# A change to a kernel

A Trainium2 kernel in Tile. Each change is traced through the code before it is run; then its result is given, and at the end why.

## The inputs

From the reference program:

~~~python
D_MODEL = 1024
BATCH = 1
SEQ = 1024
DEPTH = 1
DEC_BATCH = 8
DEC_SEQ = 1
PAST_LEN = 8192
PAGE_SIZE = 128
N_HEADS = 8
HEAD_K = D_MODEL // N_HEADS
HEAD_V = D_MODEL // N_HEADS
D_HGRN = N_HEADS * HEAD_K
D_CONV = D_MODEL
CONV_W = 3
N_META = 16
CHUNK = 32
EPS = 1e-6
SPLIT_WIDTHS = (D_HGRN, D_HGRN, N_HEADS * HEAD_V, N_HEADS * HEAD_V,
                D_CONV, D_CONV, D_CONV, D_CONV, D_MODEL, D_MODEL)
D_IN = sum(SPLIT_WIDTHS)
kernel_name = "hgrn2_shortconv_gated_hybrid_step"
_drawn_inputs = setup_inputs
def setup_inputs(seed: int = 0) -> dict:
    key = jax.random.key(seed)
    ks = jax.random.split(key, 16)
    f32 = jnp.float32
    nrm = lambda k, s, sc: jax.random.normal(k, s, f32) * sc
    return {
        "x_prompt": nrm(ks[0], (BATCH, SEQ, D_MODEL), 1.0),
        "x_sample": nrm(ks[1], (DEC_BATCH, DEC_SEQ, D_MODEL), 1.0),
        "state_hgrn": nrm(ks[2], (DEPTH, DEC_BATCH, N_HEADS, HEAD_K, HEAD_V), 0.5),
        "state_conv": nrm(ks[3], (DEPTH, DEC_BATCH, CONV_W - 1, D_CONV), 0.5),
        "meta_tokens": nrm(ks[4], (N_META, D_MODEL), 1.0),
        "w_in": nrm(ks[5], (DEPTH, D_MODEL, D_IN), D_MODEL ** -0.5),
        "norm_pre": 1.0 + nrm(ks[6], (DEPTH, D_MODEL), 0.02),
        "norm_post": 1.0 + nrm(ks[7], (DEPTH, D_MODEL), 0.02),
        "lb_logits": nrm(ks[8], (DEPTH + 1, D_HGRN), 0.5),
        "hgrn_norm": 1.0 + nrm(ks[9], (DEPTH, HEAD_V), 0.02),
        "conv_w": nrm(ks[10], (DEPTH, CONV_W, D_CONV), CONV_W ** -0.5),
        "w_a": nrm(ks[11], (DEPTH, N_HEADS * HEAD_V, D_MODEL), (N_HEADS * HEAD_V) ** -0.5),
        "w_b": nrm(ks[12], (DEPTH, D_CONV, D_MODEL), D_CONV ** -0.5),
        "w_o": nrm(ks[13], (DEPTH, D_MODEL, D_MODEL), D_MODEL ** -0.5),
    }
def setup_inputs(seed=0):
    import zlib
    import numpy as np
    out = dict(_drawn_inputs(seed))
    spreads = {}
    factors = {'norm_post': 11.742, 'hgrn_norm': 12.387}
    for name, (base, spread) in spreads.items():
        noise = np.random.default_rng([zlib.crc32(name.encode()), seed]).standard_normal(out[name].shape)
        drawn = base * np.exp(spread * noise) if base else spread * noise
        out[name] = __import__('jax').numpy.asarray(drawn.astype(out[name].dtype))
    for name, factor in factors.items():
        out[name] = (out[name] * factor).astype(out[name].dtype)
    return out
~~~

## The kernel

This version passes the check below. Parts that the changes do not touch are left out, as marked.

~~~python
from contextlib import ExitStack
import concourse.bass as bass
import concourse.tile as tile
from concourse import mybir
from concourse.masks import make_identity
from concourse._compat import with_exitstack
F32 = mybir.dt.float32
F32R = mybir.dt.float32r
I32 = mybir.dt.int32
U8 = mybir.dt.uint8
AF = mybir.ActivationFunctionType
ALU = mybir.AluOpType
EPS = 1e-6
HL = 524
HY = 516
NX = 2 * HL
NY = 2 * HY
def cap(t, off, dims):
    a = t[:]
    return bass.AP(a.tensor, a.offset + off, ap=[list(a.ap[0])] + [list(d) for d in dims])
@with_exitstack
def hybrid_step(ctx: ExitStack, tc: tile.TileContext,
# ... lines 23 to 27 left out
    const = ctx.enter_context(tc.tile_pool(name="const", bufs=1))
    sb = ctx.enter_context(tc.tile_pool(name="sb", bufs=1))
    kept = ctx.enter_context(tc.tile_pool(name="kept", bufs=1, space=bass.MemoryType.DRAM))
    psg = ctx.enter_context(tc.tile_pool(name="psg", bufs=2, space=bass.MemoryType.PSUM))
    psh = ctx.enter_context(tc.tile_pool(name="psh", bufs=4, space=bass.MemoryType.PSUM))
    xp = x_prompt[0]
    xs = x_sample.rearrange("b s d -> (b s) d")
    def abank():
        return psg.tile([128, 512], F32, name="ga", tag="ga")
    def bbank():
        return psg.tile([128, 512], F32, name="gb", tag="gb")
    def hbank():
        return psh.tile([128, 512], F32, name="h", tag="h")
    BUFS = {"x": 2, "zs": 2, "w": 3, "wq": 5, "sm": 2, "cs": 2, "sc": 2, "st": 5}
    def slot(tag, n=NX, dt=F32):
        return sb.tile([128, n], dt, name=tag, tag=tag, bufs=BUFS.get(tag, 1))
    ident = const.tile([128, 128], F32, name="ident")
    make_identity(nc, ident)
    ones_r = const.tile([128, 128], F32R, name="ones_r")
# ... lines 47 to 50 left out
    half = const.tile([128, 8], F32, name="half")
    pool.memset(half, -0.5)
    smpv = const.tile([128, 8, 4, 8], F32, name="smpv")
    smpz = const.tile([128, 64], F32, name="smpz")
    cx = const.tile([128, 272], F32, name="cx")
    def rsqrt(out, ms):
        rows, n = ms.shape[0], ms.shape[1]
        pool.tensor_scalar(out=out, in0=ms, scalar1=EPS, scalar2=None, op0=ALU.add)
        pool.tensor_tensor(out=out, in0=out, in1=half[0:rows, 0:n], op=ALU.pow)
    def small(n):
        return slot("st", n)
    def split(src, hi, lo, eng=None):
        act.copy(hi, src)
        (eng or vec).tensor_tensor(out=lo, in0=src, in1=hi.bitcast(F32), op=ALU.subtract)
    def load_quarter(src, kk):
        raw = slot("wq", HL)[:, 0:512]
        sync.dma_start(raw.rearrange("p (k c) -> p k c", k=4),
                       src[512 * kk:512 * kk + 512].rearrange("(k p) c -> p k c", p=128))
        return raw
    def weight(src, hi="w", lo="w", eng=None, places=None):
        raws = [load_quarter(src, kk) for kk in range(2)]
        hi, lo = places or (slot(hi, 1024, F32R), slot(lo, 1024, F32R))
        for kk in range(2):
            split(raws[kk], hi[:, 512 * kk:512 * kk + 512], lo[:, 512 * kk:512 * kk + 512], eng)
        return hi, lo
    def sec_of(sec, m):
        c0 = 1024 * sec + 128 * m
        return w_in[0][:, c0:c0 + 128]
    def mm3(pt, wh, wl, xh, xl, first, last, onto=False):
        pe.matmul(pt, wh, xh, start=first, stop=False, skip_group_check=onto)
        pe.matmul(pt, wh, xl, start=False, stop=False, skip_group_check=onto)
        pe.matmul(pt, wl, xh, start=False, stop=last, skip_group_check=onto)
    def factor(j):
        return slot(f"s{j}h", 4 * HL, F32R), slot(f"s{j}l", 4 * HL, F32R)
    def at(b, k):
        return tuple(p[:, HL * k:HL * k + HL] for p in b)
    def whole(h, l, out):
        pool.tensor_tensor(out=out, in0=h.bitcast(F32), in1=l.bitcast(F32), op=ALU.add)
    def drain(g):
        for _ in g:
            pass
    def weave(main, n_main, side, weights):
        total, due, k = float(sum(weights)), 0.0, 0
        for i in range(n_main):
            next(main, None)
            while k < len(weights) and due + 0.5 * weights[k] <= (i + 1) * total / n_main:
                due += weights[k]
                k += 1
                next(side, None)
        drain(side)
    def chunks_of(n):
        return (0, 256), (256, n - 256)
    CH_Y = tuple((h, c0, n) for h in range(2) for c0, n in chunks_of(HY))
    ordered = ExitStack()
    ordered.enter_context(tc.manual_schedule())
    b11, b21, t2, b12, t3, t4, b22 = (factor(j) for j in range(7))
    NT = ("u", "a", "s", "ee", "kt", "v", "x", "zs")
    norm = {}
    rows_of = const.tile([128, 4], I32, name="rows_of")
    pool.iota(rows_of, pattern=[[256, 4]], base=255, channel_multiplier=-1)
    wpre, scratch = slot("x", 1024), slot("zs", 1024)
    def load_chunk(c):
        xt = norm[c] = slot(NT[c], 1024)
        if c % 2:
            pool.indirect_dma_start(xt[:, 0:1024], None, xp,
                                    bass.IndirectOffsetOnAxis(ap=rows_of[:, c // 2:c // 2 + 1], axis=0))
        else:
            sync.dma_start(xt[:, 0:1024], xp[128 * c:128 * c + 128, :])
    scale = {}
    def square(c, rows=128):
        ms, rs = small(1), small(1)
        act.activation(out=scratch[0:rows], in_=norm[c][0:rows, 0:1024], func=AF.Square, scale=1.0 / 32.0,
                       accum_out=ms[0:rows])
        rsqrt(rs[0:rows], ms[0:rows])
        scale[c] = rs
    def normalise(c, rows=128):
        xt = norm[c][0:rows, 0:1024]
        vec.scalar_tensor_tensor(out=xt, in0=xt, scalar=scale[c][0:rows, 0:1], in1=wpre[0:rows],
                                 op0=ALU.mult, op1=ALU.mult)
    turned_ = {}
    def turn(c, kk):
        pt = turned_[c, kk] = hbank()
        for k in range(4):
            pe.transpose(pt[:, 128 * k:128 * k + 128], norm[c][:, 512 * kk + 128 * k:512 * kk + 128 * k + 128], ident)
    def turn_high(c, kk, to):
        here = [[HL, 4], [1, 128]]
        act.copy(cap(to[0], 128 * (c // 2), here), cap(turned_[c, kk], 0, [[128, 4], [1, 128]]))
    def turn_low(c, kk, to):
        here = [[HL, 4], [1, 128]]
        vec.tensor_tensor(out=cap(to[1], 128 * (c // 2), here), in0=cap(turned_.pop((c, kk)), 0, [[128, 4], [1, 128]]),
                          in1=cap(to[0], 128 * (c // 2), here).bitcast(F32), op=ALU.subtract)
    def turns(c):
        for kk in range(2):
            turn(c, kk)
    def highs(c):
        for kk in range(2):
            turn_high(c, kk, ((b11, b12), (b21, b22))[kk][c % 2])
    def lows(c):
        for kk in range(2):
            turn_low(c, kk, ((b11, b12), (b21, b22))[kk][c % 2])
    def block(c, kk):
        return norm[c][:, 512 * kk:512 * kk + 512]
    def less(out, a, b, eng):
        eng.tensor_tensor(out=out, in0=a, in1=b, op=ALU.subtract)
    def sums12(i):
        c = 2 * i
        less(block(c + 1, 0), block(c + 1, 0), block(c, 0), vec)
        less(block(c + 1, 1), block(c + 1, 1), block(c + 1, 0), vec)
    def sums34(i):
        c = 2 * i
        less(block(c, 0), block(c + 1, 1), block(c, 0), pool)
        less(block(c, 1), block(c, 1), block(c + 1, 1), pool)
    def load_small():
        xt = norm["s"] = slot("k", 1024)
        sync.dma_start(xt[0:16, 0:1024], meta_tokens)
        sync.dma_start(xt[16:24, 0:1024], xs)
    def turn_small():
        pts = [hbank(), hbank()]
        for kk in range(2):
            for k in range(4):
                c0 = 512 * kk + 128 * k
                pe.transpose(pts[kk][:, 24 * k:24 * k + 24], norm["s"][0:24, c0:c0 + 128], ident[0:24, 0:24])
        B = slot("cs", 192)
        for kk, pt in enumerate(pts):
            act.copy(cap(B, 96 * kk, [[12, 4], [48, 2], [1, 4]]), cap(pt, 16, [[24, 4], [4, 2], [1, 4]]))
            act.copy(cap(B, 96 * kk + 4, [[12, 4], [48, 2], [1, 8]]), cap(pt, 15, [[24, 4], [-8, 2], [-1, 8]]))
        return [B[:, 48 * i:48 * i + 48] for i in range(4)]
    def small_parts(src, to):
        here = [[HL, 4], [1, 12]]
        split(src.rearrange("p (k c) -> p k c", k=4), cap(to[0], 512, here), cap(to[1], 512, here))
    def comp(t, base, blocks, b, B):
        return cap(t, base, [[2 * B, blocks], [b, 2], [1, B]])
    tiles = [{} for _ in range(8)]
    vd = [kept.tile([8, 128], F32, name=f"vd{m}", tag=f"vd{m}") for m in range(8)]
    later = []
    def flush():
        todo, later[:] = later[:], []
        for f in todo:
            f()
    def of_head(m, t, h, c0, n):
        if t not in tiles[m]:
            tiles[m][t] = slot(t)
        return tiles[m][t][:, HL * h + c0:HL * h + c0 + n]
    def added(pt, s, out=None):
        if s is None:
            return pt
        out = s if out is None else out
        vec.tensor_tensor(out=out, in0=pt, in1=s, op=ALU.add)
        return out
    def sigmoid(y, n, out=None):
        sg = slot("cs", HL - 256)[:, 0:n] if out is None else out
        act.activation(out=sg, in_=y, func=AF.Sigmoid)
        return sg
    def silu(y, n, use):
        def first():
            sg = sigmoid(y, n)
            later.append(lambda: use(sg))
        later.append(first)
    def i_out(m, h, c0, n, pt, s):
        out = of_head(m, "it", h, c0, n)
        if s is None:
            act.copy(out, pt)
        else:
            added(pt, s, out)
    def f_out(m, h, c0, n, pt, s):
        out = of_head(m, "f", h, c0, n)
        y = added(pt, s, out)
        def gate():
            sigmoid(y, n, out)
            act.activation(out=out, in_=out, func=AF.Identity, scale=omlb[:, m:m + 1], bias=lb[:, m:m + 1])
        later.append(gate)
    def q_out(m, h, c0, n, pt, s):
        out = of_head(m, "x", h, c0, n)
        y = added(pt, s)
        silu(y, n, lambda sg: vec.tensor_tensor(out=out, in0=y, in1=sg, op=ALU.mult))
    def z_out(m, h, c0, n, pt, s):
        out = of_head(m, "zs", h, c0, n)
        y = added(pt, s)
        silu(y, n, lambda sg: vec.scalar_tensor_tensor(out=out, in0=y, scalar=hnorm, in1=sg, op0=ALU.mult, op1=ALU.mult))
    W_HG = [2.6, 1.7, 1.7, 1.8, 1.4, 1.2, 1.9, 1.7, 1.9] + [2.2, 1.3] * 5 + [1.2, 1.2] + [0.6, 0.8, 0.8, 0.8, 1.9, 1.9, 1.2, 1.2, 0.8, 1.2, 1.2]
    def hgrn(m):
        X, F, iT, ZS = (tiles[m][t] for t in ("x", "f", "it", "zs"))
        K = slot("k")
        act.activation(out=K, in_=F, func=AF.Copy, scale=-1.0, bias=1.0)
        V = slot("v", 1024)
        def turned(src, to, g):
            pt = hbank()
            for j in range(4):
                c0 = HL * g + 128 * j
                pe.transpose(pt[:, 128 * j:128 * j + 128], src[:, c0:c0 + 128], ident)
            act.copy(to[:, 512 * g:512 * g + 512], pt)
        for g in range(2):
            turned(iT, V, g)
        ex = slot("ex", 24)
        pool.tensor_copy(cap(ex, 0, [[12, 2], [1, 12]]), cap(iT, 512, [[HL, 2], [1, 12]]))
        yield
        both = [[HL, 2], [1, 512]]
        kms = slot("u", 1024)
        vec.tensor_tensor(out=cap(kms, 0, [[512, 2], [1, 512]]), in0=cap(K, 0, both), in1=cap(X, 0, both), op=ALU.mult)
        yield
        dh, dl = slot("kt", 1024, F32R), slot("s", 1024, F32R)
        act.copy(dh[:, 0:1024], kms[:, 0:1024])
        vec.tensor_tensor(out=cap(X, 0, both), in0=cap(X, 0, both), in1=cap(F, 0, both), op=ALU.mult)
        yield
        vec.tensor_tensor(out=dl[:, 0:1024], in0=kms[:, 0:1024], in1=dh[:, 0:1024].bitcast(F32), op=ALU.subtract)
        pt = hbank()
        pe.transpose(pt[0:24, 0:128], ex, ident)
        vms = slot("vms", 128)
        act.copy(vms[0:24], pt[0:24, 0:128])
        sync.dma_start(vd[m][0:4], vms[0:4])
        sync.dma_start(vd[m][4:8], vms[12:16])
        for i, t in enumerate((F, X, ZS)):
            pool.tensor_copy(cap(smpv, 32 * m + 8 * i, [[4, 2], [1, 4]]), cap(t, 512, [[HL, 2], [1, 4]]))
        yield
        vec.tensor_tensor(out=comp(kms, 0, 256, 1, 1), in0=comp(K, 0, 256, HL + 1, 1), in1=comp(X, 1, 256, HL - 1, 1),
                          op=ALU.mult)
        parts = slot("ee", 1024, F32R)
        ph, pl = parts[:, 0:512], parts[:, 512:1024]
        act.copy(ph, kms[:, 0:512])
        yield
        vec.tensor_tensor(out=pl, in0=kms[:, 0:512], in1=ph.bitcast(F32), op=ALU.subtract)
        A = slot("a", 1024)
        pts = [hbank(), hbank()]
        for g, pt in enumerate(pts):
            pe.matmul(pt, ones_r, dh[:, 512 * g:512 * g + 512], start=True, stop=False)
            pe.matmul(pt, ones_r, dl[:, 512 * g:512 * g + 512], start=False, stop=True)
        yield
        for g, pt in enumerate(pts):
            vec.tensor_tensor(out=cap(A, 512 * g, [[128, 4], [1, 128]]), in0=cap(pt, 0, [[128, 4], [1, 128]]),
                              in1=cap(ident, 0, [[0, 4], [1, 128]]), op=ALU.mult)
        got = hbank()
        pe.matmul(got, ones_r, ph, start=True, stop=False)
        pe.matmul(got, ones_r, pl, start=False, stop=True)
        yield
        def meta_keys():
# ... lines 286 to 297 left out
            pool.tensor_tensor(out=kv, in0=kv, in1=cap(em, 12, [[0, 8]]), op=ALU.mult)
        ee = slot("ee", 1024)
        kmt, S0 = ee[0:24, 0:128], ee[:, 128:256]
        ke = slot("ke", 24)
        def place_scores(l, pt):
            B = 1 << l
            nb = 512 // (2 * B)
            if l < 5:
                vec.copy_predicated(comp(A, B, nb, 512 - B, B),
                                    bass.AP(masks[:].tensor, masks[:].offset + 512 * l,
                                            ap=[list(masks[:].ap[0]), [2 * B, nb], [B, 2], [1, B]]),
                                    comp(pt, 0, nb, B, B))
                return
            for r in range(128 // B):
                ps, cols = slice(B * r, B * r + B), [[128, 4], [1, B]]
                off, base = B * (r - r % 2), (512 if r % 2 else B)
                part = lambda t, o: bass.AP(t.tensor, t.offset + o, ap=[list(t.ap[0])] + cols)
                act.copy(part(A[ps], base + off), part(pt[ps], B * r))
        eb, eo = F, 0
        for l in range(7):
            B = 1 << l
            nb = 512 // (2 * B)
            hb = 512 // B if l else HL
            kc = comp(K, 0, nb, HL + B, B)
            xc = comp(X, B, nb, HL - B, B)
            last = got
            if l:
                got = hbank()
                for j in range(4):
                    pe.matmul(got[:, 128 * j:128 * j + 128], kms[:, ko + 128 * j:ko + 128 * j + 128],
                              comp(X, 128 * j + B, nb // 4, HL - B, B), start=True, stop=True)
            vec.tensor_tensor(out=kc, in0=kc, in1=cap(eb, eo + 1, [[2, nb], [hb - 1, 2], [0, B]]), op=ALU.mult)
            if l:
                place_scores(l - 1, last)
            yield
            if l < 6:
                ko = 512 * ((l + 1) % 2)
                act.copy(comp(kms, ko, nb // 2, 2 * B, 2 * B), comp(K, 0, nb // 2, HL + 2 * B, 2 * B))
            vec.tensor_tensor(out=xc, in0=xc, in1=cap(eb, eo, [[2, nb], [hb + 1, 2], [0, B]]), op=ALU.mult)
            no = 1024 - 1024 // B
            vec.tensor_tensor(out=cap(ee, no, [[nb, 2], [1, nb]]), in0=cap(eb, eo, [[hb, 2], [2, nb]]),
                              in1=cap(eb, eo + 1, [[hb, 2], [2, nb]]), op=ALU.mult)
            eb, eo = ee, no
            if l == 0:
                meta_keys()
                pool.memset(cap(ke, 0, [[12, 2], [1, 4]]), 0.0)
                pool.tensor_copy(cap(ke, 4, [[12, 2], [1, 8]]), cap(K, 516, [[HL, 2], [1, 8]]))
            if l == 4:
                pt = hbank()
                pe.transpose(pt[0:24, 0:128], ke, ident)
                act.copy(kmt, pt[0:24, 0:128])
            if l == 6:
                pt = hbank()
                pe.matmul(pt[:, 0:128], kmt, vms[0:24], start=True, stop=True)
                act.copy(S0, pt[:, 0:128])
            yield
        KT = slot("kt", 1024)
        place_scores(6, got)
        yield
        turned(K, KT, 0)
        yield
        turned(K, KT, 1)
        yield
        S = slot("s", 1024)
        prev = S0
        states = [prev]
        onb = slot("u", 1024)
        def new_states(g):
            pt = hbank()
            for j in range(4):
                t = 4 * g + j
                i = 4 * (t % 2) + t // 2
                pe.matmul(pt[:, 128 * j:128 * j + 128], KT[:, 128 * i:128 * i + 128], V[:, 128 * i:128 * i + 128],
                          start=True, stop=True)
            return pt
        def chain(g, pt):
            nonlocal prev
            for j in range(4):
                t = 4 * g + j
                i = 4 * (t % 2) + t // 2
                cur = S[:, 128 * t:128 * t + 128]
                vec.scalar_tensor_tensor(out=cur, in0=prev, scalar=eb[:, eo + i:eo + i + 1],
                                         in1=pt[:, 128 * j:128 * j + 128], op0=ALU.mult, op1=ALU.add)
                prev = cur
                states.append(prev)
        def read_half(g):
            pt = hbank()
            for j in range(4):
                t = 4 * g + j
                c = 512 * (t % 2) + 128 * (t // 2)
                o = pt[:, 128 * j:128 * j + 128]
                pe.matmul(o, A[:, c:c + 128], V[:, c:c + 128], start=True, stop=False)
                cx_ = HL * (t % 2) + 128 * (t // 2)
                pe.matmul(o, X[:, cx_:cx_ + 128], states[t], start=False, stop=True)
            ms = small(4)
            for j in range(4):
                act.activation(out=onb[:, 512 * g + 128 * j:512 * g + 128 * j + 128],
                               in_=pt[:, 128 * j:128 * j + 128], func=AF.Square,
                               scale=128.0 ** -0.5, accum_out=ms[:, j:j + 1])
            rs = small(4)
            rsqrt(rs, ms)
            return pt, rs
        def scaled(g, pt, rs):
            vec.tensor_tensor(out=cap(onb, 512 * g, [[128, 4], [1, 128]]), in0=cap(pt, 0, [[128, 4], [1, 128]]),
                              in1=cap(rs, 0, [[1, 4], [0, 128]]), op=ALU.mult)
        def back(g):
            pt = hbank()
            for j in range(4):
                pe.transpose(pt[:, 128 * j:128 * j + 128], onb[:, 512 * g + 128 * j:512 * g + 128 * j + 128], ident)
            return pt
        def gated(g, pt):
            z = cap(ZS, 256 * g, [[128, 2], [HL, 2], [1, 128]])
            vec.tensor_tensor(out=z, in0=cap(pt, 0, [[256, 2], [128, 2], [1, 128]]), in1=z, op=ALU.mult)
        p0 = new_states(0)
        yield
        chain(0, p0)
        p1 = new_states(1)
        yield
        chain(1, p1)
        r0 = read_half(0)
        yield
        sync.dma_start(hgrn_p_out[0, 0, m], S[:, 896:1024])
        scaled(0, *r0)
        r1 = read_half(1)
        yield
        scaled(1, *r1)
        yield
        b0 = back(0)
        yield
        gated(0, b0)
        b1 = back(1)
        yield
        gated(1, b1)
        for h in range(2):
            sync.dma_start(oz_d[m][:, HY * h:HY * h + HY], ZS[:, HL * h:HL * h + HY])
        yield
    def spilled(name):
        return [kept.tile([128, NY], F32, name=f"{name}{m}", tag=f"{name}{m}") for m in range(8)]
    oz_d, ob_d, ga_d, gb_d = (spilled(n) for n in ("oz", "ob", "ga", "gb"))
    def strassen(pairs, tail):
        raws, sums, ops = {}, {}, {}
        def after(j, c, c0, n, o, of_c, held, evac, end):
            cols = slice(c0, c0 + n)
            if j in (0, 2, 4):
                act.copy(held[j][:, cols], o)
            if j == 1:
                evac(0, 0, c0, n, o, held[0][:, cols])
            if j == 4:
                later.append(lambda: evac(1, 1, c0, n, of_c[:, 0:n], held[4][:, cols]))
            if j == 5:
                evac(1, 0, c0, n, o, None)
            if j == 6:
                evac(0, 1, c0, n, o, held[2][:, cols])
                if c:
                    end()
        def load(p, r, kk):
            if p < len(pairs):
                raws[p, r, kk] = load_quarter(pairs[p][0][r], kk)
        def add(p):
            if p < len(pairs):
                a11, a21, a22 = raws[p, 0, 0], raws[p, 1, 0], raws[p, 1, 1]
                s2, s3 = sums[p] = [slot("sm", 512)[:, 0:512] for _ in range(2)]
                pool.tensor_tensor(out=s3, in0=a11, in1=a21, op=ALU.subtract)
                pool.tensor_tensor(out=a21, in0=a21, in1=a22, op=ALU.add)
                pool.tensor_tensor(out=s2, in0=a21, in1=a11, op=ALU.subtract)
        def source(i):
            p, j = divmod(i, 7)
            s2, s3 = sums.get(p, (None, None))
            if j == 6:
                return s2
            return (raws[p, 0, 0], raws[p, 0, 1], s2, raws[p, 1, 0], s3, raws[p, 1, 1])[j] if j != 2 else s2
        def high(i):
            if i < 7 * len(pairs):
                w = ops[i] = slot("w", 1024, F32R)
                act.copy(w[:, 0:512], source(i))
        def low(i):
            p, j = divmod(i, 7)
            if i < 7 * len(pairs):
                w = ops[i]
                (pool if j in pairs[p][2] else vec).tensor_tensor(
                    out=w[:, 512:1024], in0=source(i), in1=w[:, 0:512].bitcast(F32), op=ALU.subtract)
                if j == 2:
                    s2 = sums[p][0]
                    pool.tensor_tensor(out=s2, in0=raws[p, 0, 1], in1=s2, op=ALU.subtract)
        for r, kk in ((0, 0), (0, 1), (1, 0), (1, 1)):
            load(0, r, kk)
        for i in range(2):
            high(i)
            low(i)
        add(0)
        yield
        for p, (_, chunks, _, evac, end) in enumerate(pairs):
            spare = p % 2 and p >= FREE_H
            pa, pb = [hbank() if spare else abank() for _ in range(2)], [bbank(), bbank()]
            held = {}
            for j in range(7):
                i = 7 * p + j
                if j == 0:
                    load(p + 1, 0, 0)
                    load(p + 1, 0, 1)
                if j in (1, 2):
                    load(p + 1, 1, j - 1)
                if j == 3:
                    pc = [bbank(), bbank()]
                w = ops.pop(i)
                dst = (pa, pb, pa, pc, pa, pa, pc)[j] if j > 2 else (pa, pb, pa)[j]
                onto = j in (2, 4, 5, 6)
                if j in (0, 2, 4):
                    held[j] = slot("sc", HL)
                for c, ((c0, n), pt) in enumerate(zip(chunks, dst)):
                    o = pt[:, 0:n]
                    for k in range(4):
                        xh, xl = at(factors[j], k)
                        mm3(o, w[:, 128 * k:128 * k + 128], w[:, 512 + 128 * k:640 + 128 * k],
                            xh[:, c0:c0 + n], xl[:, c0:c0 + n], k == 0 and not onto, k == 3, onto)
                    flush()
                    (low if c else high)(i + 2)
                    if j == 4 and c:
                        add(p + 1)
                    later.append(lambda a=(j, c, c0, n, o, pc[c] if j > 2 else None, held, evac, end): after(*a))
                    if c and p == len(pairs) - 1 and j in tail:
                        tail[j]()
                    yield
        while later:
            flush()
    def head_pairs(m):
        def pair(secs, outs, n):
            return (tuple(sec_of(x, m) for x in secs), chunks_of(n), () if m else (1, 3, 5),
                    lambda r, h, c0, w, pt, s: outs[r](m, h, c0, w, pt, s), lambda: None)
        return [pair((2, 1), (i_out, f_out), HL), pair((0, 3), (q_out, z_out), HY)]
    NEW = 128
    conv = {}
    def u_pair(m):
        got = []
        def u_out(h, c0, n, a):
            C, U = got
            b = C[:, HL * h + c0:HL * h + c0 + n]
            eng = pool if h else vec
            j = c0 // 128
            cols = lambda v, o, dims: bass.AP(v.tensor, v.offset + o, ap=[list(v.ap[0])] + dims)
            eng.tensor_tensor(out=cap(U, (520 if h else 2) + 130 * j, [[130, 2], [1, 128]]),
                              in0=cols(a, 0, [[128, 2], [1, 128]]), in1=cols(b, 0, [[128, 2], [1, 128]]), op=ALU.mult)
            if n > 256:
                eng.tensor_tensor(out=U[:, 1040 + 6 * h:1046 + 6 * h], in0=a[:, 256:262], in1=b[:, 256:262], op=ALU.mult)
        def evac(r, h, c0, n, pt, s):
            if not got:
                got.extend((slot("it"), slot("x", 1052)))
            C = got[0]
            if r == h:
                vec.tensor_tensor(out=C[:, HL * h + c0:HL * h + c0 + n], in0=pt, in1=s, op=ALU.add)
            elif s is None:
                u_out(h, c0, n, pt)
            else:
                vec.tensor_tensor(out=s, in0=pt, in1=s, op=ALU.add)
                u_out(h, c0, n, s)
        def end():
            U = got[1]
# ... lines 555 to 561 left out
            T = conv[m] = slot("zs", NY)
            def taps(h):
                d4 = [[130, 4], [1, 128]]
                o4 = cap(T, HY * h, [[128, 4], [1, 128]])
                sh = (520 + 2, 520 + 1, 520) if h else (0, 1, 2)
                act.activation(out=o4, in_=cap(U, sh[0], d4), func=AF.Copy, scale=tap(0, m))
                for j in (1, 2):
                    vec.scalar_tensor_tensor(out=o4, in0=cap(U, sh[j], d4), scalar=tap(j, m), in1=o4,
                                             op0=ALU.mult, op1=ALU.add)
            def sample_taps():
                ts = cap(T, 512, [[HY, 2], [1, 4]])
                past = lambda r: cap(cx, 16 * m + r, [[8, 2], [2, 4]])
                vec.tensor_scalar(out=ts, in0=past(0), scalar1=tap(0, m), scalar2=None, op0=ALU.mult)
                vec.scalar_tensor_tensor(out=ts, in0=past(1), scalar=tap(1, m), in1=ts, op0=ALU.mult, op1=ALU.add)
                vec.scalar_tensor_tensor(out=ts, in0=cap(U, 1040, smp), scalar=tap(2, m), in1=ts,
                                         op0=ALU.mult, op1=ALU.add)
            later.append(lambda: (taps(0), later.append(lambda: (taps(1), sample_taps()))))
        return (sec_of(5, m), sec_of(6, m)), chunks_of(518), (), evac, end
    def b_pair(m):
        def evac(r, h, c0, n, pt, s):
            t = conv[m][:, HY * h + c0:HY * h + c0 + n]
            y = added(pt, s)
            if r == 0:
                vec.tensor_tensor(out=t, in0=t, in1=y, op=ALU.mult)
            else:
                def rest(sg):
                    vec.tensor_tensor(out=sg, in0=y, in1=sg, op=ALU.mult)
                    vec.tensor_tensor(out=t, in0=t, in1=sg, op=ALU.mult)
                silu(y, n, rest)
        def end():
            later.append(lambda: later.append(lambda: later.append(
                lambda: sync.dma_start(ob_d[m], conv[m][:, 0:NY]))))
        return (sec_of(4, m), sec_of(7, m)), chunks_of(HY), (), evac, end
    def gate_pair(sec, m, dst):
        def evac(r, h, c0, n, pt, s):
            y = added(pt, s)
            def gate():
                out = slot("cs", HL - 256)[:, 0:n] if s is None else s
                sigmoid(y, n, out)
                sync.dma_start(dst[m + r][:, HY * h + c0:HY * h + c0 + n], out)
            later.append(gate)
        return (sec_of(sec, m), sec_of(sec, m + 1)), chunks_of(HY), (), evac, lambda: None
    def context_out():
        for g in range(2):
            pt = hbank()
            for j in range(4):
                c = NEW + 18 * (4 * g + j)
                pe.transpose(pt[0:18, 128 * j:128 * j + 128], cx[:, c:c + 18], ident)
            nct = slot("sm", 512)
            act.copy(nct[0:18], pt[0:18])
            sync.dma_start(conv_p_out[0, 0][:, 512 * g:512 * g + 512], nct[0:2])
            sync.dma_start(conv_s_out[0].rearrange("b j d -> (b j) d")[:, 512 * g:512 * g + 512], nct[2:18])
    def sample_state(m):
        sin, vb = slot(("a", "u")[m % 2], 1024), slot(("ee", "v")[m % 2], 1024)
        sync.dma_start(sin.rearrange("p (b v) -> p b v", b=8), state_hgrn[0, :, m].rearrange("b k v -> k b v"))
        vda = vd[m][:]
        sync.dma_start(vb.rearrange("p (b v) -> p b v", b=8),
                       bass.AP(vda.tensor, vda.offset, ap=[[0, 128], [128, 8], [1, 128]]))
        return sin, vb
    N_SAMPLE = 11
    def sample_steps():
        loaded = sample_state(0)
        for m in range(8):
            f, q, z, kk = (cap(smpv, 32 * m + 8 * i, [[1, 8]]) for i in range(4))
            sin, vb = loaded
            pool.tensor_scalar(out=kk, in0=f, scalar1=-1.0, scalar2=1.0, op0=ALU.mult, op1=ALU.add)
            if m < 7:
                loaded = sample_state(m + 1)
            yield
            s3 = [[128, 8], [1, 128]]
            over = lambda i: cap(smpv, 32 * m + 8 * i, [[1, 8], [0, 128]])
            vec.tensor_tensor(out=cap(sin, 0, s3), in0=cap(sin, 0, s3), in1=over(0), op=ALU.mult)
            pool.tensor_copy(cap(qz, 0, [[33, 8]]), q)
            yield
            vec.tensor_tensor(out=cap(vb, 0, s3), in0=cap(vb, 0, s3), in1=over(3), op=ALU.mult)
            yield
            vec.tensor_tensor(out=sin, in0=sin, in1=vb, op=ALU.add)
            sync.dma_start(hgrn_s_out[0, :, m].rearrange("b k v -> k b v"), sin.rearrange("p (b v) -> p b v", b=8))
            yield
            yield
            pt = hbank()
            for b in (0, 2, 4, 6, 1, 3, 5, 7):
                q0 = 32 * (b // 2)
                pe.matmul(pt[q0:q0 + 32, 0:128], qz[:, 32 * b:32 * b + 32], sin[:, 128 * b:128 * b + 128],
                          start=(b % 2 == 0), stop=(b % 2 == 1))
            yield
            act.copy(vb[:, 0:128], pt[:, 0:128])
            yield
            pt = hbank()
            pe.transpose(pt[:, 0:128], vb[:, 0:128], ident)
            yield
            ov, o3 = cap(pt, 0, [[34, 4], [1, 2]]), [[2, 4], [1, 2]]
            so = slot("so", 24)
            act.activation(out=cap(so, 0, o3), in_=ov, func=AF.Square)
            vec.tensor_tensor(out=cap(so, 8, o3), in0=ov, in1=cap(smpv, 32 * m + 16, o3), op=ALU.mult)
            yield
            pt = hbank()
            pe.matmul(pt[:, 0:8], ones, so[:, 0:8], start=True, stop=True)
            yield
            act.activation(out=so[:, 16:24], in_=pt[:, 0:8], func=AF.Copy, scale=1.0 / 128.0)
            rsqrt(so[:, 16:24], so[:, 16:24])
            pool.tensor_tensor(out=smpz[:, 8 * m:8 * m + 8], in0=so[:, 8:16], in1=so[:, 16:24], op=ALU.mult)
            yield
    def place(tag, n, dt=F32R):
        t = slot(tag, n * NX, dt)
        return [t[:, NX * i:NX * i + NY] for i in range(n)]
    def one(*tags, dt=F32R):
        return [place(t, 1, dt)[0] for t in tags]
    RAWS = ("it", "u", "v", "a", "ee")
    def fill(src, parts, ks, places):
        raws = {}
        for k in ks:
            raws[k] = slot(RAWS[k % 5], NY)
            sync.dma_start(raws[k], src[k])
            if src is oz_d:
                pool.tensor_copy(cap(raws[k], 512, [[HY, 2], [1, 4]]), cap(smpz, 8 * k, [[4, 2], [1, 4]]))
        his, los = places
        for k, hi, lo in zip(ks, his, los):
            split(raws[k][:, 0:NY], hi, lo)
            parts[k] = hi, lo
    def in_factor(j):
        return place(f"s{j}h", 2), place(f"s{j}l", 2)
    pa, pb = {}, {}
    tail = {j: lambda ks=ks, f=f: fill(oz_d, pa, ks, in_factor(f))
            for j, ks, f in ((0, (0, 1), 0), (1, (2, 3), 1), (2, (4, 5), 2), (3, (6, 7), 3))}
    gates = [gate_pair(8, m, ga_d) for m in (0, 2, 4, 6)] + [gate_pair(9, m, gb_d) for m in (0, 2, 4, 6)]
    stream_of = [head_pairs(0)[1]]
    for m in range(1, 8):
        vf, qz_ = head_pairs(m)
        stream_of += [gates[m - 1], vf, qz_]
    stream_of += [f(m) for m in range(8) for f in (u_pair, b_pair)] + [gates[7]]
    FREE_H = 25
    stream = strassen(stream_of, tail)
    C0, C1 = chunks_of(HL)
    factors = [b11, b21, t2, b12, t3, t4, b22]
    load_chunk(0)
    load_chunk(1)
    load_chunk(3)
    sync.dma_start(wpre, norm_pre.broadcast_to([128, 1024]))
    load_chunk(2)
    ri = [load_quarter(sec_of(2, 0), kk) for kk in range(2)]
    pv = slot("sm", 512)
# ... lines 704 to 711 left out
    def w_high(r, w, kk):
        act.copy(w[0][:, 512 * kk:512 * kk + 512], r[kk])
    def w_low(r, w, kk):
        ks = slice(512 * kk, 512 * kk + 512)
        pool.tensor_tensor(out=w[1][:, ks], in0=r[kk], in1=w[0][:, ks].bitcast(F32), op=ALU.subtract)
    def plain(w, h, c0, n):
        pt = (abank if w is wi else bbank)()[:, 0:n]
        for k in range(8):
            xh, xl = at(((b11, b12), (b21, b22))[k // 4][h], k % 4)
            ks = slice(128 * k, 128 * k + 128)
            mm3(pt, w[0][:, ks], w[1][:, ks], xh[:, c0:c0 + n], xl[:, c0:c0 + n], k == 0, k == 7)
        return lambda: (i_out if w is wi else f_out)(0, h, c0, n, pt, None)
    square(0)
    load_chunk(5)
# ... lines 726 to 763 left out
    vecs = const.tile([128, 41], F32, name="vecs")
    act.copy(vecs, pvp[:, 0:41])
    hnorm = vecs[:, 40:41]
    def tap(j, m):
        return vecs[:, 16 + 8 * j + m:17 + 8 * j + m]
    lbt = const.tile([128, 4, 8], F32, name="lbt")
# ... lines 770 to 787 left out
    e2()
    flush()
    e2 = plain(wf, 1, *C0)
    normalise(5)
    s11, s12, s21, s22 = turn_small()
    for b, to in ((s11, b11), (s12, b12), (s21, b21), (s22, b22)):
# ... lines 794 to 804 left out
    e2()
    flush()
    highs(7)
    lows(7)
# ... lines 809 to 823 left out
    e2()
    flush()
    turn(5, 1)
    turn(7, 1)
# ... lines 828 to 831 left out
    e1()
    later.append(e2)
    masks = const.tile([128, 5, 4, 128], U8, name="masks")
    def later_sets():
        todo = [(c + 1, 0, b12) for c in (0, 2, 4, 6)] + [(c, 0, t3) for c in (0, 2, 4, 6)]
        todo += [(c, 1, t4) for c in (0, 2, 4, 6)]
        for n in range(0, 14, 2):
            for c, kk, to in todo[n:n + 2]:
                turn(c, kk)
            if n == 2:
                small_parts(s12, b12)
            if n == 4:
                small_parts(s11, t3)
                small_parts(s21, t4)
            for c, kk, to in todo[n - 2:n] if n else ():
                turn_high(c, kk, to)
                turn_low(c, kk, to)
            yield
        cst = slot("v", 1024)
        sync.dma_start(cst[0:16, 0:1024], state_conv[0].rearrange("b j d -> (b j) d"))
        pf = slot("k", 256, I32)
        pool.iota(pf[:, 0:128], pattern=[[0, 128]], base=0, channel_multiplier=1)
        pool.iota(pf[:, 128:256], pattern=[[1, 128]], base=0, channel_multiplier=0)
        for l in range(5):
            if l:
                vec.tensor_scalar(out=pf[:, 0:256], in0=pf[:, 0:256], scalar1=1, scalar2=None,
                                  op0=ALU.logical_shift_right)
            vec.tensor_tensor(out=masks[:, l], in0=cap(pf, 0, [[0, 4], [1, 128]]), in1=cap(pf, 128, [[0, 4], [1, 128]]),
                              op=ALU.is_equal)
        yield
        cp = hbank()
        for m in range(8):
            pe.transpose(cp[:, 16 * m:16 * m + 16], cst[0:16, 128 * m:128 * m + 128],
                         ident[0:16, 0:16])
        act.copy(cx[:, 0:128], cp[:, 0:128])
        yield
    weave(stream, 14, later_sets(), [1] * 9)
    for m in range(8):
        weave(stream, 42, hgrn(m), W_HG)
    qz = slot("kt", 256)
    pool.memset(qz, 0.0)
    weave(stream, 14 * 13 - 6, sample_steps(), [1] * (8 * N_SAMPLE))
    drain(stream)
    context_out()
    ordered.close()
    merged = place("s4h", 2, F32) + place("s4l", 2, F32) + place("s5h", 2, F32) + place("s5l", 2, F32)
    def y_gemm(w, parts, evac):
        wh, wl = w
        banks = [b() for b in ((hbank,) * 4 if y_gemm.n % 2 else (abank, abank, bbank, bbank))]
        y_gemm.n += 1
        for k in range(8):
            ks = slice(128 * k, 128 * k + 128)
            xh, xl = parts[k]
            for (h, c0, n), pt in zip(CH_Y, banks):
                o = HY * h + c0
                mm3(pt[:, 0:n], wh[:, ks], wl[:, ks], xh[:, o:o + n], xl[:, o:o + n], k == 0, k == 7)
        for (h, c0, n), pt in zip(CH_Y, banks):
            evac(slice(HY * h + c0, HY * h + c0 + n), pt[:, 0:n])
    y_gemm.n = 0
    def gate_in(src, m):
        g = slot("x")
        sync.dma_start(g[:, 0:NY], src[m])
        return g
    def w_y(w, m):
        return weight(w[0][:, 128 * m:128 * m + 128], lo=("f", "s")[m % 2])
    wa = w_y(w_a, 0)
    ga = gate_in(ga_d, 0)
    for m in range(8):
        w, g = wa, ga
        if m < 7:
            wa, ga = w_y(w_a, m + 1), gate_in(ga_d, m + 1)
        else:
            wb, gb = w_y(w_b, 0), gate_in(gb_d, 0)
        y_gemm(w, pa, lambda ys, pt: vec.tensor_tensor(out=merged[m][:, ys], in0=pt, in1=g[:, ys], op=ALU.mult))
        if m == 1:
            fill(ob_d, pb, (0, 1), in_factor(6))
        if m == 3:
            fill(ob_d, pb, (2, 3), (one("zs", "k"), one("zs", "kt")))
    fill(ob_d, pb, (4, 5), in_factor(0))
    fill(ob_d, pb, (6, 7), in_factor(1))
    gp, wo = {}, {}
    smp = slot("vms", 128, F32R)
    def out_weight(k, hi, lo):
        wo[k] = hi[:, 0:1024], lo[:, 0:1024]
        for h in range(2):
            raw, hs = slot("wq", 512), slice(512 * h, 512 * h + 512)
            sync.dma_start(raw[:, 0:512], w_o[0][128 * k:128 * k + 128, hs])
            split(raw[:, 0:512], hi[:, hs], lo[:, hs])
    def merged_parts(m, hi, lo):
        gp[m] = hi, lo
        M = merged[m]
        view = lambda q, off, dims: bass.AP(q.tensor, q.offset + off, ap=[list(q.ap[0])] + dims)
        for so_, sd, do, dd in ((0, [[128, 4], [1, 128]], 0, [[256, 4], [1, 128]]),
                                (HY + 127, [[128, 4], [-1, 128]], 128, [[256, 4], [1, 128]])):
            split(view(M, so_, sd), view(hi, do, dd), view(lo, do, dd))
        s4 = [[4, 2], [1, 4]]
        split(view(M, 512, [[HY, 2], [1, 4]]), cap(smp, 16 * m, s4), cap(smp, 16 * m + 8, s4))
    for m in range(8):
        w, g = wb, gb
        if m < 7:
            wb, gb = w_y(w_b, m + 1), gate_in(gb_d, m + 1)
        def ev(ys, pt):
            vec.tensor_tensor(out=g[:, ys], in0=pt, in1=g[:, ys], op=ALU.mult)
            vec.tensor_tensor(out=merged[m][:, ys], in0=merged[m][:, ys], in1=g[:, ys], op=ALU.add)
        y_gemm(w, pb, ev)
        if m in (1, 2):
            (h0, h1), (l0, l1) = in_factor(m + 1)
            out_weight(2 * m - 2, h0, l0)
            out_weight(2 * m - 1, h1, l1)
        if m in (3, 4):
            merged_parts(m - 3, *one(*(("it", "v"), ("a", "ee"))[m - 3]))
        if m == 5:
            merged_parts(2, *place("s4h", 2))
# ... lines 945 to 947 left out
    out_weight(5, *one("zs", "zs"))
    merged_parts(5, *one("k", "kt"))
    out_weight(6, *place("s0h", 2))
    merged_parts(6, *place("s0l", 2))
# ... lines 952 to 955 left out
    def residual(rows, y, ms, xt, dst):
        rs = small(1)
        vec.tensor_scalar(out=rs[0:rows], in0=ms[0:rows, 0:1], scalar1=ms[0:rows, 1:2], scalar2=EPS,
                          op0=ALU.add, op1=ALU.add)
        pool.tensor_tensor(out=rs[0:rows], in0=rs[0:rows], in1=half[0:rows, 0:1], op=ALU.pow)
        for h in range(2):
            hs = slice(512 * h, 512 * h + 512)
            vec.scalar_tensor_tensor(out=y[0:rows, hs], in0=y[0:rows, hs], scalar=rs[0:rows, 0:1],
                                     in1=xt[h][0:rows], op0=ALU.mult, op1=ALU.add)
            sync.dma_start(dst[:, hs], y[0:rows, hs])
    def half_out(rows, src, y, ms, h):
        hs = slice(512 * h, 512 * h + 512)
        sq = slot("sm", 512)
        act.activation(out=sq[0:rows], in_=src, func=AF.Square, scale=1.0 / 32.0, accum_out=ms[0:rows, h:h + 1])
        vec.tensor_tensor(out=y[0:rows, hs], in0=src, in1=wpost[0:rows, hs], op=ALU.mult)
    def token_in(t):
        xt = [slot("wq", 512)[:, 0:512] for h in range(2)]
        for h in range(2):
            sync.dma_start(xt[h], xp[128 * t:128 * t + 128, 512 * h:512 * h + 512])
        return xt
    def out_step(t, h, k, pt):
        ts, hs = slice(128 * t, 128 * t + 128), slice(512 * h, 512 * h + 512)
        gh, gl = gp[k]
        wh, wl = wo[k]
        mm3(pt, gh[:, ts], gl[:, ts], wh[:, hs], wl[:, hs], k == 0, k == 7)
# ... lines 981 to 1012 left out
_INS = ['x_prompt', 'x_sample', 'state_hgrn', 'state_conv', 'meta_tokens', 'w_in', 'norm_pre', 'norm_post',
        'lb_logits', 'hgrn_norm', 'conv_w', 'w_a', 'w_b', 'w_o']
_OUTS = [((1, 1024, 1024), 'float32'), ((8, 1, 1024), 'float32'), ((1, 1, 8, 128, 128), 'float32'),
         ((1, 8, 8, 128, 128), 'float32'), ((1, 1, 2, 1024), 'float32'), ((1, 8, 2, 1024), 'float32')]
def kernel(**inputs):
# ... lines 1018 to 1022 left out
    for name in _INS:
        a = _np.ascontiguousarray(inputs[name])
        arrays[f"in_{name}_dram"] = a
        args.append(nc.dram_tensor(f"in_{name}_dram", a.shape, mybir.dt.from_np(a.dtype), kind="ExternalInput").ap())
    for i, (shape, dtype) in enumerate(_OUTS):
        dt = mybir.dt.from_np(_np.dtype(dtype))
        args.append(nc.dram_tensor(f"out_{i}_dram", shape, dt, kind="ExternalOutput").ap())
# ... lines 1030 to 1034 left out
~~~

## The check

Each version is built for the chip and then run in the instruction-level simulator with its race detector on. The run must end, and the outputs must be finite and agree with the reference within bounds. A version can fail by a data race, a semaphore race, a deadlock, NaN or inf, wrong values, a read of memory that it has not written, or a refusal by the build. The simulator fills memory that was never written with NaN and refuses most reads of bytes that still belong to an earlier tile. Tile gives a tile its slot at its first write; tiles of one tag take their slots in the order in which the code first writes them, while other ready work may be reordered; a deadlock over slots is found when the kernel is built.

## Change 1, to the kernel above

~~~diff
--- before.py
+++ after.py
@@ -183,6 +183,12 @@
     tiles = [{} for _ in range(8)]
     vd = [kept.tile([8, 128], F32, name=f"vd{m}", tag=f"vd{m}") for m in range(8)]
     later = []
+    staged = [True]
+    def then(f):
+        if staged[0]:
+            later.append(f)
+        else:
+            f()
     def flush():
         todo, later[:] = later[:], []
         for f in todo:
@@ -205,7 +211,7 @@
         def first():
             sg = sigmoid(y, n)
             later.append(lambda: use(sg))
-        later.append(first)
+        then(first)
     def i_out(m, h, c0, n, pt, s):
         out = of_head(m, "it", h, c0, n)
         if s is None:
@@ -218,7 +224,7 @@
         def gate():
             sigmoid(y, n, out)
             act.activation(out=out, in_=out, func=AF.Identity, scale=omlb[:, m:m + 1], bias=lb[:, m:m + 1])
-        later.append(gate)
+        then(gate)
     def q_out(m, h, c0, n, pt, s):
         out = of_head(m, "x", h, c0, n)
         y = added(pt, s)
@@ -227,11 +233,13 @@
         out = of_head(m, "zs", h, c0, n)
         y = added(pt, s)
         silu(y, n, lambda sg: vec.scalar_tensor_tensor(out=out, in0=y, scalar=hnorm, in1=sg, op0=ALU.mult, op1=ALU.mult))
-    W_HG = [2.6, 1.7, 1.7, 1.8, 1.4, 1.2, 1.9, 1.7, 1.9] + [2.2, 1.3] * 5 + [1.2, 1.2] + [0.6, 0.8, 0.8, 0.8, 1.9, 1.9, 1.2, 1.2, 0.8, 1.2, 1.2]
+    W_HG = [0.8, 1.7, 1.7, 1.8, 1.4, 1.2, 1.9, 3.3] + [3.2] * 5 + [2.2] + [0.8, 0.8, 0.8, 1.9, 1.9, 1.2, 1.2, 1.2, 1.2]
     def hgrn(m):
         X, F, iT, ZS = (tiles[m][t] for t in ("x", "f", "it", "zs"))
         K = slot("k")
         act.activation(out=K, in_=F, func=AF.Copy, scale=-1.0, bias=1.0)
+        for i, t in enumerate((F, X, ZS)):
+            pool.tensor_copy(cap(smpv, 32 * m + 8 * i, [[4, 2], [1, 4]]), cap(t, 512, [[HL, 2], [1, 4]]))
         V = slot("v", 1024)
         def turned(src, to, g):
             pt = hbank()
@@ -259,8 +267,6 @@
         act.copy(vms[0:24], pt[0:24, 0:128])
         sync.dma_start(vd[m][0:4], vms[0:4])
         sync.dma_start(vd[m][4:8], vms[12:16])
-        for i, t in enumerate((F, X, ZS)):
-            pool.tensor_copy(cap(smpv, 32 * m + 8 * i, [[4, 2], [1, 4]]), cap(t, 512, [[HL, 2], [1, 4]]))
         yield
         vec.tensor_tensor(out=comp(kms, 0, 256, 1, 1), in0=comp(K, 0, 256, HL + 1, 1), in1=comp(X, 1, 256, HL - 1, 1),
                           op=ALU.mult)
@@ -327,12 +333,11 @@
                     pe.matmul(got[:, 128 * j:128 * j + 128], kms[:, ko + 128 * j:ko + 128 * j + 128],
                               comp(X, 128 * j + B, nb // 4, HL - B, B), start=True, stop=True)
             vec.tensor_tensor(out=kc, in0=kc, in1=cap(eb, eo + 1, [[2, nb], [hb - 1, 2], [0, B]]), op=ALU.mult)
-            if l:
-                place_scores(l - 1, last)
-            yield
             if l < 6:
                 ko = 512 * ((l + 1) % 2)
                 act.copy(comp(kms, ko, nb // 2, 2 * B, 2 * B), comp(K, 0, nb // 2, HL + 2 * B, 2 * B))
+            if l:
+                place_scores(l - 1, last)
             vec.tensor_tensor(out=xc, in0=xc, in1=cap(eb, eo, [[2, nb], [hb + 1, 2], [0, B]]), op=ALU.mult)
             no = 1024 - 1024 // B
             vec.tensor_tensor(out=cap(ee, no, [[nb, 2], [1, nb]]), in0=cap(eb, eo, [[hb, 2], [2, nb]]),
@@ -353,7 +358,6 @@
             yield
         KT = slot("kt", 1024)
         place_scores(6, got)
-        yield
         turned(K, KT, 0)
         yield
         turned(K, KT, 1)
@@ -421,7 +425,6 @@
         r1 = read_half(1)
         yield
         scaled(1, *r1)
-        yield
         b0 = back(0)
         yield
         gated(0, b0)
@@ -443,7 +446,7 @@
             if j == 1:
                 evac(0, 0, c0, n, o, held[0][:, cols])
             if j == 4:
-                later.append(lambda: evac(1, 1, c0, n, of_c[:, 0:n], held[4][:, cols]))
+                then(lambda: evac(1, 1, c0, n, of_c[:, 0:n], held[4][:, cols]))
             if j == 5:
                 evac(1, 0, c0, n, o, None)
             if j == 6:
@@ -490,6 +493,8 @@
             spare = p % 2 and p >= FREE_H
             pa, pb = [hbank() if spare else abank() for _ in range(2)], [bbank(), bbank()]
             held = {}
+            if p == len(pairs) - 1:
+                tail["load"]()
             for j in range(7):
                 i = 7 * p + j
                 if j == 0:
@@ -514,7 +519,7 @@
                     (low if c else high)(i + 2)
                     if j == 4 and c:
                         add(p + 1)
-                    later.append(lambda a=(j, c, c0, n, o, pc[c] if j > 2 else None, held, evac, end): after(*a))
+                    then(lambda a=(j, c, c0, n, o, pc[c] if j > 2 else None, held, evac, end): after(*a))
                     if c and p == len(pairs) - 1 and j in tail:
                         tail[j]()
                     yield
@@ -599,7 +604,7 @@
                 out = slot("cs", HL - 256)[:, 0:n] if s is None else s
                 sigmoid(y, n, out)
                 sync.dma_start(dst[m + r][:, HY * h + c0:HY * h + c0 + n], out)
-            later.append(gate)
+            then(gate)
         return (sec_of(sec, m), sec_of(sec, m + 1)), chunks_of(HY), (), evac, lambda: None
     def context_out():
         for g in range(2):
@@ -667,28 +672,41 @@
         return [t[:, NX * i:NX * i + NY] for i in range(n)]
     def one(*tags, dt=F32R):
         return [place(t, 1, dt)[0] for t in tags]
-    RAWS = ("it", "u", "v", "a", "ee")
-    def fill(src, parts, ks, places):
+    RAWS = ("it", "u", "v", "a", "ee", "f", "k", "kt")
+    def load_in(src, ks, tags):
         raws = {}
         for k in ks:
-            raws[k] = slot(RAWS[k % 5], NY)
+            raws[k] = slot(tags[k % len(tags)], NY)
             sync.dma_start(raws[k], src[k])
             if src is oz_d:
                 pool.tensor_copy(cap(raws[k], 512, [[HY, 2], [1, 4]]), cap(smpz, 8 * k, [[4, 2], [1, 4]]))
-        his, los = places
-        for k, hi, lo in zip(ks, his, los):
-            split(raws[k][:, 0:NY], hi, lo)
-            parts[k] = hi, lo
+        return raws
+    def parts_of(raw, k, parts, hi, lo):
+        split(raw[:, 0:NY], hi, lo)
+        parts[k] = hi, lo
+    def fill(src, parts, ks, places):
+        raws = load_in(src, ks, RAWS[:5])
+        for k, hi, lo in zip(ks, *places):
+            parts_of(raws[k], k, parts, hi, lo)
     def in_factor(j):
         return place(f"s{j}h", 2), place(f"s{j}l", 2)
     pa, pb = {}, {}
-    tail = {j: lambda ks=ks, f=f: fill(oz_d, pa, ks, in_factor(f))
-            for j, ks, f in ((0, (0, 1), 0), (1, (2, 3), 1), (2, (4, 5), 2), (3, (6, 7), 3))}
+    turn_in, homes = {}, {}
+    def at_tail(ks):
+        def go():
+            for k in ks:
+                if k not in homes:
+                    his, los = in_factor(k // 2)
+                    homes.update({k + i: (his[i], los[i]) for i in range(2)})
+                parts_of(turn_in[k], k, pa, *homes[k])
+        return go
+    tail = {j: at_tail(ks) for j, ks in enumerate(((0,), (1, 2), (3, 4), (5,), (6,), (7,)))}
+    tail["load"] = lambda: turn_in.update(load_in(oz_d, range(8), RAWS))
     gates = [gate_pair(8, m, ga_d) for m in (0, 2, 4, 6)] + [gate_pair(9, m, gb_d) for m in (0, 2, 4, 6)]
     stream_of = [head_pairs(0)[1]]
     for m in range(1, 8):
         vf, qz_ = head_pairs(m)
-        stream_of += [gates[m - 1], vf, qz_]
+        stream_of += [vf, gates[m - 1], qz_]
     stream_of += [f(m) for m in range(8) for f in (u_pair, b_pair)] + [gates[7]]
     FREE_H = 25
     stream = strassen(stream_of, tail)
@@ -866,8 +884,12 @@
         act.copy(cx[:, 0:128], cp[:, 0:128])
         yield
     weave(stream, 14, later_sets(), [1] * 9)
+    ordered.close()
+    staged[0] = False
     for m in range(8):
         weave(stream, 42, hgrn(m), W_HG)
+    staged[0] = True
+    ordered.enter_context(tc.manual_schedule())
     qz = slot("kt", 256)
     pool.memset(qz, 0.0)
     weave(stream, 14 * 13 - 6, sample_steps(), [1] * (8 * N_SAMPLE))
~~~

### Trace

1. The diff, hunk by hunk.
   - `staged`/`then` are added: when `staged[0]` is false, a callback runs at once.
   - `silu`'s `first`, the `f_out` gate, the `j == 4` evac, the per-step `after` and the `gate_pair` gate go through `then`. Tags involved: sc, cs, f, it, x, zs; banks ga, gb.
   - `W_HG` becomes 8+5+1+9 = 23 weights.
   - The copies of F, X, ZS columns 512..515 into `smpv` move from piece 4 of `hgrn` to piece 1.
   - In the level loop a yield goes, and the `kms` copy now precedes `place_scores` (tags u, k, a, h). Two later yields go.
   - `tail["load"]` and `at_tail` replace the four-entry tail; `RAWS` grows by f, k, kt.
   - `stream_of` becomes vf, gate, qz.
   - `ordered` is closed and `staged` made false around the eight hgrn weaves, then both are restored.

2. Do the weights match the pieces? Pieces: 1 K/V, 2 `kms`, 3 `dh`, 4 `dl`, 5 `ph`, 6 `pl`, 7 `got`, 8 to 14 for l=0..6, 15 and 16 for `turned`, 17 to 23 to the end. That is 23. The sum is 13.8+16+2.2+11.0 = 43.0, so each main step is worth 43/42 = 1.024.

3. Level loop, l=1: `got` reads `kms` at ko=512, then the copy writes ko=0. l=2 reads 0 and writes 512. `place_scores` touches only A, masks and the bank `last`. K is updated by the `kc` line before the copy in both versions. The swap changes no value.

4. Does the new pair order break tag f (one slot)? With `then` immediate, vf(m+1) first writes F at `j == 4`, about main step 9. Piece 8 falls due when 10.5+1.65 = 12.15 is covered, at step 12, and it still reads F(m) as `eb`. In a fixed order that would block. Here `ordered.close()` has run, so F(m)'s readers can be scheduled ahead of the waiting write. They need tags k, u, ee, kt, s and h banks, none of which waits on F(m+1). No cycle appears in the printed lines (`meta_keys` is partly left out).

5. `it` is read in piece 1, and the next `it` is first written at j=1. x and zs have two slots: X(m) and X(m+1) coexist. For m=7, U(0) takes the other x slot and U(1) comes near step 39, when X(7) is nearly finished; reordering is available there too.

6. Immediate `after`: j=0 copies pa to held before j=2 accumulates. j=4 reads pc before j=6 accumulates onto it. `use` runs at the next flush, ahead of that step's `after`. In a steady state held[2] is therefore last read, in traced order, before the next pair's held[0] is first written.

7. Are the moved `smpv` reads still behind their writers? Columns 512..515 of half 1 of X come from `q_out` via `evac(0, 1, ...)` at j=6, c=1, with c0=256 and n=260, so columns 256..515. `added(pt, s)` only writes held[2]; X itself is written by `use`, the `vec.tensor_tensor(out=out, in0=y, in1=sg)` that `first` always queues by `later.append`. In half 0 and in ZS the writers are j=1, j=4 and j=5 callbacks, earlier.

8. Head m≥1, if the stream is exactly at a pair boundary when the weave begins: j=6, c=1 ran unstaged at the previous weave's last step, so `use` sits in `later`. Step 1 of the new weave flushes it, then piece 1 comes (0.4 <= 1.024). The order is right for that alignment.

9. Head 0 crosses the switch. Its qz pair runs in the weave with `later_sets`, while `staged[0]` is true. The most advanced alignment is that all 14 steps are done and `later` holds `after` for j=6, c=1. (`strassen` has one preparatory yield; whether an omitted line consumed it is not visible.) Then `staged[0] = False`.
   - Weave m=0, main step 1: matmuls of the next pair, `flush()` takes `todo`, and `after` runs `evac`, `q_out`, `added`, `silu`. `then(first)` runs `sigmoid` now and appends `use` to the fresh `later`. The step yields.
   - Side, piece 1: 0.5*0.8 = 0.4 <= 1.024, so it runs now. It traces `pool.tensor_copy(cap(smpv, 0+8, ...), cap(X, 512, [[HL, 2], [1, 4]]))`, which reads X at 512..515 and at 1036..1039.
   - Main step 2: `flush()` traces `use`, the first write of X 780..1039.
   The read of 1036..1039 is traced ahead of its only writer.

10. Could the other alignment rescue it? If the first weave consumed the preparatory yield, j=6, c=1 itself runs in main step 1 of weave m=0. `first` runs immediately and `use` still waits for step 2, so the read is again early, and the same for every later head. Both alignments fail.

11. Can the open schedule put them right? No: dependencies follow traced order, so the later write waits for the earlier read (write after read). Piece 2, the `kms` product, falls at 0.8+0.85 = 1.65, after step 2, and is in order; the old `smpv` copy in piece 4 was later still. Only the moved copy is exposed.

12. What do those bytes hold? Tag x had earlier tiles, `wpre` (1024 columns) and norm[6] (1024 columns), in 1048-column slots. Tile X(0) has not written 1036..1039, so the read meets memory this tile never wrote: beyond column 1023 no x-tag tile in the printed lines wrote at all.

13. A side effect of the same switch: in step 1, `after` for j=0 writes the new held[0] before `use` reads held[2]. The schedule is open, and `use` depends on nothing of the new tile, so it can go first. No deadlock follows.

14. Tail: the last pair is p=38. `load_in` puts eight oz tiles in it, u, v, a, ee, f, k, kt; the sample weave ends six steps before this pair. `at_tail`: j=0 fills s0, j=1 finishes s0? Corrected: ks (1,2) puts k=1 in s0's second half and k=2 in s1 after j=1; j=2 puts k=4 in s2; j=4 puts k=6 in s3. Each factor is overwritten only after its own j. This closes.

15. Weighing: slot order, level loop and tail hold up. The moved `smpv` copy of head 0 reads four X columns whose writer is traced one main step later, certain on every schedule. The forecast is a refused read of unwritten memory at that copy, ahead of any NaN in the sample outputs.

Verdict before the run: it reads memory that it has not written, or goes out of bounds (chance of passing: 5 in 100).

### Result

The version read memory that it had not written, or went out of bounds.

~~~text
RuntimeError: Attempt to read data for sbuf tensor x_771 (id: 82) accessed memory that's partially uninitialized
~~~

## Trying a fix

Steps 9 to 11 found it: the message's partly unwritten tile x_771 is likely X(0), whose columns 1036..1039 the first `smpv` copy reads before `use`. Piece 2 is the earliest piece behind that write in both alignments; moving only the copy keeps the new weights and immediate callbacks.

~~~diff
--- before.py
+++ after.py
@@ -239,6 +239,4 @@
         K = slot("k")
         act.activation(out=K, in_=F, func=AF.Copy, scale=-1.0, bias=1.0)
-        for i, t in enumerate((F, X, ZS)):
-            pool.tensor_copy(cap(smpv, 32 * m + 8 * i, [[4, 2], [1, 4]]), cap(t, 512, [[HL, 2], [1, 4]]))
         V = slot("v", 1024)
         def turned(src, to, g):
@@ -254,4 +252,6 @@
         yield
         both = [[HL, 2], [1, 512]]
+        for i, t in enumerate((F, X, ZS)):
+            pool.tensor_copy(cap(smpv, 32 * m + 8 * i, [[4, 2], [1, 4]]), cap(t, 512, [[HL, 2], [1, 4]]))
         kms = slot("u", 1024)
         vec.tensor_tensor(out=cap(kms, 0, [[512, 2], [1, 512]]), in0=cap(K, 0, both), in1=cap(X, 0, both), op=ALU.mult)
~~~

Piece 2 becomes due at 1.65, above 1.024 and below 2.048, so main step 2 has already flushed `use`. Columns 512..515 and 1036..1039 are untouched by the later updates of X, so the values stay those of the old place. No slot or yield is added. The remaining risk is a fault in the open schedule or the new tail, neither of which the first run need have reached. Chance of passing: 83 in 100.

The patched version passed the check.

The pass confirms that the `smpv` copy in piece 2 reads columns already written; the patched version was not run on a chip. The patch moves nothing but this copy, and of the copy's three sources only X has the tag `x`, so the tile of the message was an X. The patch cures the fault: each copy now follows `use` in traced order. It gives up one piece of the copy's earlier start, and still sits two pieces ahead of its old place. Queuing `use` through `then` in `silu` would be another place to mend, which no run tested.

## Why change 1 failed

The rule, from the checker's terms and the message, is that most reads, this copy's among them, may touch only bytes that their tile has written. In the base kernel, head 0's `use` is traced in main step 3 (step 4 in the alignment of step 10, still ahead of that step's piece), piece 2 in step 4 and the `smpv` copy in step 7, and piece 1 did not read X.

A chip would be harmed (not run): the traced order makes the write follow the read, so `smpv` takes leftover bytes as `q` of four samples in head 0, and in the alignment of step 10 in the later heads too.

The trace in hindsight. The forecast of the trace was right. Step 9 decided it, with step 7's finding that `first` always queues `use`. One detail of step 12 is false: `U` is `slot("x", 1052)`, and tiles of one tag share slots sized to the largest, so the x slots hold 1052 columns, not 1048. Nothing rested on it.

Recounted: 23 pieces, sum 43.0, piece 8 due at 12.15 in step 12, U(1) first written at step 39 if the weave starts on a pair boundary, p=38 last, and the sample weave ending at step 526 against 532 if the stream starts it on a pair boundary.

Step 9's list was incomplete but did not mislead: at the switch `later` also holds `use` for half 0 of `ZS` and `first` for `q_out` half 1, columns 0..255. Steps 9 and 10 left the preparatory yield open because lines are left out. The patched version's pass does not settle it, since piece 2 follows `use` in either alignment.

The slot doubts of steps 4 and 5, the tail of step 14 and the overlap of step 13 all stand in the patched version too, which ran to its end without a deadlock.

To carry over. When a change moves a read to an earlier piece of an interleaved generator, or switches deferred callbacks to immediate ones, list what the queue still holds at the switch and count the flushes until the last writer of the read columns is traced.
